# A change to a kernel

A Trainium2 kernel in Tile. Each change is traced through the code before it is run; then its result is given, and at the end why.

## The inputs

From the reference program:

~~~python
D_MODEL = 2048
BATCH = 1
SEQ = 256
DEPTH = 1
HEAD_DIM = 128
MIXER_HEADS = D_MODEL // 256
BRANCH_WIDTH = MIXER_HEADS * HEAD_DIM
N_BRANCHES = 3
FOX_HEADS = MIXER_HEADS
FOX_HEAD_DIM = HEAD_DIM
FOX_W = FOX_HEADS * FOX_HEAD_DIM
Q_BLOCK = 128
MLA_HEADS = MIXER_HEADS
MLA_Q_RANK = D_MODEL // 4
MLA_KV_RANK = D_MODEL // 4
MLA_NOPE_DIM = 128
MLA_ROPE_DIM = 64
MLA_V_DIM = 128
ROPE_THETA = 10000.0
GDN_HEADS = MIXER_HEADS
GDN_HEAD_DIM = HEAD_DIM
GDN_W = GDN_HEADS * GDN_HEAD_DIM
GDN_CONV = 4
GDN_CHUNK = 64
D_FF = 4 * D_MODEL
EPS = 1e-6
IN_SPLIT_SIZES = (FOX_W, FOX_W, FOX_W, FOX_HEADS,
                  MLA_Q_RANK, MLA_KV_RANK, MLA_ROPE_DIM,
                  3 * GDN_W, GDN_W, GDN_HEADS, GDN_HEADS,
                  N_BRANCHES * D_MODEL)
D_IN = sum(IN_SPLIT_SIZES)
kernel_name = 'hybrid_fox_mla_gdn_gated_parallel_block'
_drawn_inputs = setup_inputs
def setup_inputs(seed: int = 0) -> dict:
    key = jax.random.key(seed)
    ks = jax.random.split(key, 20)
    nrm = lambda k, shape, fan_in: jax.random.normal(k, shape, jnp.float32) * (fan_in ** -0.5)
    gain = lambda k, shape: 1.0 + 0.02 * jax.random.normal(k, shape, jnp.float32)
    dt = jnp.exp(jax.random.uniform(ks[10], (DEPTH, GDN_HEADS), jnp.float32,
                                    minval=math.log(1e-3), maxval=math.log(1e-1)))
    return {
        'x': jax.random.normal(ks[0], (BATCH, SEQ, D_MODEL), jnp.float32),
        'attn_norm': gain(ks[1], (DEPTH, D_MODEL)),
        'w_in': nrm(ks[2], (DEPTH, D_MODEL, D_IN), D_MODEL),
        'fox_fgate_bias': 2.0 + 0.5 * jax.random.normal(ks[3], (DEPTH, FOX_HEADS), jnp.float32),
        'mla_q_norm': gain(ks[4], (DEPTH, MLA_Q_RANK)),
        'mla_kv_norm': gain(ks[5], (DEPTH, MLA_KV_RANK)),
        'w_mla_uq': nrm(ks[6], (DEPTH, MLA_Q_RANK, MLA_HEADS, MLA_NOPE_DIM + MLA_ROPE_DIM), MLA_Q_RANK),
        'w_mla_ukv': nrm(ks[7], (DEPTH, MLA_KV_RANK, MLA_HEADS, MLA_NOPE_DIM + MLA_V_DIM), MLA_KV_RANK),
        'gdn_conv': nrm(ks[8], (DEPTH, GDN_CONV, 3 * GDN_W), GDN_CONV),
        'gdn_a_log': jnp.log(jax.random.uniform(ks[9], (DEPTH, GDN_HEADS), jnp.float32, minval=1.0, maxval=16.0)),
        'gdn_dt_bias': dt + jnp.log(-jnp.expm1(-dt)),
        'gdn_out_norm': gain(ks[11], (DEPTH, GDN_HEAD_DIM)),
        'w_branch': nrm(ks[12], (DEPTH, N_BRANCHES, BRANCH_WIDTH, D_MODEL), BRANCH_WIDTH),
        'w_out': nrm(ks[13], (DEPTH, D_MODEL, D_MODEL), D_MODEL),
        'mlp_norm': gain(ks[14], (DEPTH, D_MODEL)),
        'w_up': nrm(ks[15], (DEPTH, D_MODEL, D_FF), D_MODEL),
        'w_down': nrm(ks[16], (DEPTH, D_FF, D_MODEL), D_FF),
        'final_norm': gain(ks[17], (D_MODEL,)),
    }
def setup_inputs(seed=0):
    import zlib
    import numpy as np
    out = dict(_drawn_inputs(seed))
    spreads = {}
    factors = {'attn_norm': 4.028,
     'mla_q_norm': 24.116,
     'mla_kv_norm': 25.509,
     'gdn_out_norm': 21.669,
     'mlp_norm': 12.03,
     'final_norm': 22.374,
     'fox_fgate_bias': 2.991}
    for name, (base, spread) in spreads.items():
        noise = np.random.default_rng([zlib.crc32(name.encode()), seed]).standard_normal(out[name].shape)
        drawn = base * np.exp(spread * noise) if base else spread * noise
        out[name] = __import__('jax').numpy.asarray(drawn.astype(out[name].dtype))
    for name, factor in factors.items():
        out[name] = (out[name] * factor).astype(out[name].dtype)
    return out
~~~

## The kernel

This version passes the check below. Parts that the changes do not touch are left out, as marked.

~~~python
import math
from contextlib import ExitStack
from itertools import chain
import numpy as np
import concourse.bass as bass
import concourse.tile as tile
from concourse import mybir
from concourse._compat import with_exitstack
F32 = mybir.dt.float32
F32R = mybir.dt.float32r
I32 = mybir.dt.int32
AF = mybir.ActivationFunctionType
ALU = mybir.AluOpType
AX = mybir.AxisListType
P = 128
DM = 2048
S = 256
NH = 8
HD = 128
DFF = 8192
EPS = 1e-6
NEG = -1.0e30
C_FQ, C_FK, C_FV, C_FF = 0, 1024, 2048, 3072
C_CQ, C_CKV, C_KPE = 3080, 3592, 4104
C_GQKV, C_GZ, C_GB, C_GA, C_GATE = 4168, 7240, 8264, 8272, 8280
K_ID, K_U, K_MASK, K_M1, K_M2, K_COS, K_SIN, K_TI = 0, 128, 256, 512, 640, 768, 832, 896
K_W = K_TI + 512
WARM = 7
def shape_constants():
    c = np.zeros((P, K_W), np.float32)
    j = np.arange(P)
    c[:, K_ID:K_ID + P] = np.eye(P, dtype=np.float32)
    c[:, K_U:K_U + P] = (j[:, None] <= j[None, :])
    c[:, K_MASK + P:K_MASK + 2 * P] = np.where(j[None, :] > j[:, None], np.float32(-NEG), np.float32(0))
    b = j // 32
    c[:, K_M1:K_M1 + P] = (b[None, :] == b[:, None] + 1) & (b[:, None] % 2 == 0)
    c[:, K_M2:K_M2 + P] = (j[:, None] < 64) & (j[None, :] >= 64)
    inv = np.float32(10000.0) ** (-np.arange(0, 64, 2, dtype=np.float32) / np.float32(64))
    ang = np.arange(S, dtype=np.float32)[:, None] * inv[None, :].astype(np.float32)
    c[:, K_COS:K_COS + 64] = np.cos(ang).astype(np.float32).reshape(2, P, 32).transpose(1, 0, 2).reshape(P, 64)
    c[:, K_SIN:K_SIN + 64] = np.sin(ang).astype(np.float32).reshape(2, P, 32).transpose(1, 0, 2).reshape(P, 64)
    ti = np.zeros((2, 64, 16, 32), np.float32)
    for h in range(2):
        for k in range(16):
            ti[h, :, k, h * 16 + k] = 1.0
    c[:, K_TI:] = ti.reshape(P, 512)
    return c
@with_exitstack
def decoder_kernel(ctx: ExitStack, tc: tile.TileContext, x, attn_norm, w_in, fox_fgate_bias, mla_q_norm,
                   mla_kv_norm, w_mla_uq, w_mla_ukv, gdn_conv, gdn_a_log, gdn_dt_bias, gdn_out_norm,
                   w_branch, w_out, mlp_norm, w_up, w_down, final_norm, consts, out, dbg=None):
    nc = tc.nc
    V, A, PE, G = nc.vector, nc.scalar, nc.tensor, nc.gpsimd
    x, out = x[0], out[0]
    w_in, w_uq, w_ukv = w_in[0], w_mla_uq[0], w_mla_ukv[0]
    def pool(name, bufs, space=None):
        if space is None:
            return ctx.enter_context(tc.tile_pool(name=name, bufs=bufs))
        return ctx.enter_context(tc.tile_pool(name=name, bufs=bufs, space=space))
    cp = pool("cp", 1)
    wp = pool("wp", 4)
    mp = pool("mp", 1)
    tp = pool("tp", 3)
    sp = pool("sp", 1)
    pm = pool("pm", 4, bass.MemoryType.PSUM)
    px = pool("px", 4, bass.MemoryType.PSUM)
    dp = pool("dp", 1, bass.MemoryType.DRAM)
    cnt = [0]
    def nm(s):
        cnt[0] += 1
        return f"{s}_{cnt[0]}"
    def big(s, dt=F32, tag="m8"):
        return mp.tile([P, 2048], dt, tag=tag, name=nm(s), bufs=13 if tag == "m8" else 1)
    def t2(s="t2", dt=F32):
        return tp.tile([P, 512], dt, tag="t2", name=nm(s), bufs=8)
    def me(s):
        return tp.tile([P, 512], F32, tag="me", name=nm(s), bufs=3)
    def psx(s="px"):
        return px.tile([P, 512], F32, tag="px", name=nm(s))
    def small(shape, s="sm"):
        return sp.tile(shape, F32, tag=nm(s), name=nm(s))
    cst = cp.tile([P, K_W], F32, tag="cst", name="cst")
    nc.sync.dma_start(out=cst[:, 0:P], in_=consts[:, 0:P])
    ident = cst[:, K_ID:K_ID + P]
    U = cst[:, K_U:K_U + P]
    ones = cp.tile([P, P], F32, tag="ones", name="ones")
    V.memset(ones, 1.0)
    gv = [cp.tile([n, P], F32, tag=f"gv{n}", name=f"gv{n}") for n in (16, 24)]
    nc.scalar.dma_start(out=gv[0], in_=attn_norm[0].rearrange("(a p) -> a p", p=P))
    xs = [big(f"x{t}") for t in range(2)]
    def load_x(q):
        for t in range(2):
            nc.sync.dma_start(out=xs[t][:, q * 512:(q + 1) * 512], in_=x[t * P:(t + 1) * P, q * 512:(q + 1) * 512])
    load_x(0)
    for src, r, n in ((mlp_norm, 0, 16), (mla_q_norm, 16, 4), (mla_kv_norm, 20, 4)):
        nc.gpsimd.dma_start(out=gv[1][r:r + n, :], in_=src[0].rearrange("(a p) -> a p", p=P))
    nc.gpsimd.dma_start(out=cst[:, P:], in_=consts[:, P:])
    gcol = cp.tile([P, 40], F32, tag="gcol", name="gcol")
    warm = psx("warm")
    for _ in range(WARM):
        PE.matmul(warm[:, 0:P], lhsT=ones, rhs=ones, start=True, stop=True)
    def gains(g, c, n):
        p = psx("gv")
        PE.transpose(p[:, 0:n], gv[g], ident[0:n, 0:n])
        V.tensor_copy(out=gcol[:, c:c + n], in_=p[:, 0:n])
    gains(0, 0, 16)
    def transpose_pair(src, ct0, kt0, g0, H, L):
        pv = psx("tr").rearrange("p (a b) -> p a b", a=2)
        for a in range(2):
            for t in range(2):
                PE.transpose(pv[:, a, t * P:(t + 1) * P], src(t, ct0 + a), ident)
        for a in range(2):
            g = gcol[:, g0 + a:g0 + a + 1]
            hh = H(kt0 + a)
            A.activation(out=hh, in_=pv[:, a, :], func=AF.Copy, scale=g)
            V.scalar_tensor_tensor(out=L(kt0 + a), in0=pv[:, a, :], scalar=g, in1=hh.bitcast(F32),
                                   op0=ALU.mult, op1=ALU.subtract)
    def hl_pair(s):
        h = [big(s + "H", F32R).rearrange("p (k t) -> p k t", t=S) for _ in range(2)]
        l = [big(s + "L", F32R).rearrange("p (k t) -> p k t", t=S) for _ in range(2)]
        return (lambda k: h[k // 8][:, k % 8, :]), (lambda k: l[k // 8][:, k % 8, :]), h, l
    uH, uL, _, _ = hl_pair("u")
    def rsqrt_(dst, src, n, s):
        yi = small([P, n], s + "i")
        y = small([P, n], s + "y")
        t = small([P, n], s + "t")
        h = small([P, n], s + "h")
        V.tensor_scalar(out=yi.bitcast(I32), in0=src.bitcast(I32), scalar1=1, scalar2=None, op0=ALU.logical_shift_right)
        V.tensor_scalar(out=h, in0=src, scalar1=-0.5, scalar2=None, op0=ALU.mult)
        V.tensor_scalar(out=y.bitcast(I32), in0=yi.bitcast(I32), scalar1=-1, scalar2=0x5F3759DF, op0=ALU.mult, op1=ALU.add)
        for it in range(3):
            if n == 1:
                V.scalar_tensor_tensor(out=t, in0=y, scalar=h, in1=y, op0=ALU.mult, op1=ALU.mult)
            else:
                V.tensor_tensor(out=t, in0=y, in1=y, op=ALU.mult)
                V.tensor_tensor(out=t, in0=t, in1=h, op=ALU.mult)
            V.scalar_tensor_tensor(out=dst if it == 2 else y, in0=t, scalar=1.5, in1=y, op0=ALU.add, op1=ALU.mult)
    ssx = small([P, 2, 4], "ssx")
    def x_prep():
        for q in range(4):
            if q < 3:
                load_x(q + 1)
            for c in (4 * q, 4 * q + 2):
                transpose_pair(lambda t, k: xs[t][:, k * P:(k + 1) * P], c, c, c, uH, uL)
            yield
        for t in range(2):
            for q in range(4):
                j = t2("junk")
                A.activation(out=j, in_=xs[t][:, q * 512:(q + 1) * 512], func=AF.Square, accum_out=ssx[:, t, q:q + 1])
        rstd_of(ssx, 4, DM, "rx", rstd)
        gains(1, 16, 24)
        yield
    def rstd_of(ss, parts, n, s, r=None):
        m = small([P, 2], s + "m")
        V.tensor_reduce(out=m, in_=ss, axis=AX.X, op=ALU.add)
        V.tensor_scalar(out=m, in0=m, scalar1=1.0 / n, scalar2=EPS, op0=ALU.mult, op1=ALU.add)
        r = small([P, 2], s + "r") if r is None else r
        rsqrt_(r, m, 2, s)
        return r
    rstd = small([P, 2], "rstd")
    CK = 2
    def gemm(lhsH, lhsL, W, row0, KT, blocks, evac):
        for bi, (c0, n) in enumerate(blocks):
            ps = [pm.tile([P, 512], F32, tag="mm", name=nm("mm")) for _ in range(2)]
            for kc in range(0, KT, CK):
                raw = wp.tile([P, CK, 512], F32, tag="raw", name=nm("raw"), bufs=4)
                r0 = row0 + kc * P
                nc.sync.dma_start(out=raw[:, :, :n], in_=W[r0:r0 + CK * P, c0:c0 + n].rearrange("(k p) n -> p k n", p=P))
                wh = wp.tile([P, CK, 512], F32R, tag="wh", name=nm("wh"), bufs=3)
                wl = wp.tile([P, CK, 512], F32R, tag="wl", name=nm("wl"), bufs=3)
                A.copy(out=wh[:, :, :n], in_=raw[:, :, :n])
                V.tensor_tensor(out=wl[:, :, :n], in0=raw[:, :, :n], in1=wh[:, :, :n].bitcast(F32), op=ALU.subtract)
                for kk in range(CK):
                    k = kc + kk
                    for t in range(2):
                        sl = slice(t * P, (t + 1) * P)
                        last = k == KT - 1
                        PE.matmul(ps[t][:, :n], lhsT=lhsH(k)[:, sl], rhs=wh[:, kk, :n], start=(k == 0), stop=False)
                        PE.matmul(ps[t][:, :n], lhsT=lhsH(k)[:, sl], rhs=wl[:, kk, :n], start=False, stop=False)
                        PE.matmul(ps[t][:, :n], lhsT=lhsL(k)[:, sl], rhs=wh[:, kk, :n], start=False, stop=last)
                if kc + CK < KT:
                    yield
            for t in range(2):
                evac(bi, t, ps[t][:, :n])
            yield
    def run(*gens):
        for g in gens:
            for _ in g:
                pass
    def weave(main, side):
        for _ in main:
            next(side, None)
    def wait(n):
        return range(n)
    def until(gen, mark):
        for r in gen:
            yield
            if r == mark:
                return
    def w_cols(blocks, evac):
        return gemm(uH, uL, w_in, 0, 16, blocks, evac)
    def split_blocks(c0, c1):
        k = -(-(c1 - c0) // 512)
        w = -(-(c1 - c0) // (4 * k)) * 4
        r = []
        while c0 < c1:
            r.append((c0, min(w, c1 - c0)))
            c0 += w
        return r
    evc = [0]
    def scaled_evac(o, i, t):
        evc[0] += 1
        if evc[0] % 2:
            A.activation(out=o, in_=i, func=AF.Copy, scale=rstd[:, t:t + 1])
        else:
            V.tensor_scalar(out=o, in0=i, scalar1=rstd[:, t:t + 1], scalar2=None, op0=ALU.mult)
    def ev_copy(o, i):
        evc[0] += 1
        if evc[0] % 2:
            A.copy(out=o, in_=i)
        else:
            V.tensor_copy(out=o, in_=i)
    cw_r = cp.tile([96, P], F32, tag="cw_r", name="cw_r")
    cw = cp.tile([P, 96], F32, tag="cw", name="cw")
    vec = cp.tile([P, 24 + HD], F32, tag="vec", name="vec")
    dtb, alog, fbias, onorm = vec[:, 0:8], vec[:, 8:16], vec[:, 16:24], vec[:, 24:24 + HD]
    def load_vectors():
        nc.gpsimd.dma_start(out=cw_r, in_=gdn_conv[0].rearrange("j (c p) -> (j c) p", p=P))
        for src, o, n in ((gdn_dt_bias, 0, 8), (gdn_a_log, 8, 8), (fox_fgate_bias, 16, 8), (gdn_out_norm, 24, HD)):
            nc.gpsimd.dma_start(out=vec[:, o:o + n], in_=src.broadcast_to([P, n]))
        yield
        yield
        p = psx("cw")
        PE.transpose(p[:, 0:96], cw_r, ident[0:96, 0:96])
        V.tensor_copy(out=cw, in_=p[:, 0:96])
        yield
    def softplus_parts(z, n, s):
        ab = small([P, n], s + "a")
        V.scalar_tensor_tensor(out=ab, in0=z, scalar=-1.0, in1=z, op0=ALU.mult, op1=ALU.max)
        e = small([P, n], s + "e")
        A.activation(out=e, in_=ab, func=AF.Exp, scale=-1.0)
        d = small([P, n], s + "d")
        V.tensor_scalar(out=d, in0=e, scalar1=2.0, scalar2=None, op0=ALU.add)
        V.reciprocal(out=d, in_=d)
        r = small([P, n], s + "r")
        V.tensor_tensor(out=r, in0=e, in1=d, op=ALU.mult)
        r2 = small([P, n], s + "q")
        V.tensor_tensor(out=r2, in0=r, in1=r, op=ALU.mult)
        p = small([P, n], s + "p")
        V.tensor_scalar(out=p, in0=r2, scalar1=2.0 / 17, scalar2=2.0 / 15, op0=ALU.mult, op1=ALU.add)
        for k in (13, 11, 9, 7, 5, 3, 1):
            V.tensor_tensor(out=p, in0=p, in1=r2, op=ALU.mult)
            V.tensor_scalar(out=p, in0=p, scalar1=2.0 / k, scalar2=None, op0=ALU.add)
        V.tensor_tensor(out=p, in0=p, in1=r, op=ALU.mult)
        return p, e
    def bc(ap, n):
        return ap.unsqueeze(2).broadcast_to(list(ap.shape) + [n])
    def attention(logits, bias, vtile, o):
        blk = (slice(0, P), slice(P, 384))
        pp, pT = {}, {}
        def weights(h):
            ps = psx("lg")
            logits(h, ps)
            sl = t2("sl")[:, 0:384]
            p = t2("pp")[:, 0:384]
            st = tp.tile([P, 6], F32, tag="st", name=nm("st"), bufs=6)
            for t, r in enumerate(blk):
                V.tensor_tensor_reduce(out=sl[:, r], in0=ps[:, r], in1=bias(h, t), scale=1.0, scalar=3.0e38,
                                       op0=ALU.add, op1=ALU.min, accum_out=st[:, t:t + 1])
            for t, r in enumerate(blk):
                A.activation(out=p[:, r], in_=sl[:, r], func=AF.Exp, scale=-1.0, bias=st[:, t:t + 1], accum_out=st[:, 2 + t:3 + t])
            V.reciprocal(out=st[:, 4:6], in_=st[:, 2:4])
            for t, r in enumerate(blk):
                V.tensor_scalar(out=p[:, r], in0=p[:, r], scalar1=st[:, 4 + t:5 + t], scalar2=None, op0=ALU.mult)
            pp[h] = p
        def turn(h):
            pt = psx("pT")
            for b in range(3):
                PE.transpose(pt[:, b * P:(b + 1) * P], pp[h][:, b * P:(b + 1) * P], ident)
            pT[h] = t2("pT")[:, 0:384]
            A.copy(out=pT[h], in_=pt[:, 0:384])
        def values(h):
            po = psx("po")
            hs = slice(h * P, (h + 1) * P)
            PE.matmul(po[:, 0:S], lhsT=vtile[:, 0, hs], rhs=pT[h][:, 0:S], start=True, stop=False)
            PE.matmul(po[:, P:S], lhsT=vtile[:, 1, hs], rhs=pT[h][:, S:384], start=False, stop=True)
            A.copy(out=o[:, h, :], in_=po[:, 0:S])
        for i in range(NH + 4):
            if i < NH:
                weights(i)
            if 0 <= i - 2 < NH:
                turn(i - 2)
            if 0 <= i - 4 < NH:
                values(i - 4)
            yield
    spilled = {}
    def spill(o, s):
        d = dp.tile([P, 2048], F32, tag=s, name=s)
        nc.gpsimd.dma_start(out=d, in_=o.rearrange("p h t -> p (h t)"))
        return d
    lat = big("lat", tag="m8a").rearrange("p (t c) -> p t c", t=2)
    latk = sp.tile([P, 2, 72], F32, tag="latk", name="latk")
    blocks = split_blocks(C_FF, C_GQKV)
    def lat_evac(bi, t, ps):
        c0, n = blocks[bi]
        for a, b, d in ((C_FF, C_CQ, latk[:, t, 0:8]), (C_CQ, C_KPE, lat[:, t, :]), (C_KPE, C_GQKV, latk[:, t, 8:72])):
            lo, hi = max(a, c0), min(b, c0 + n)
            if lo < hi:
                scaled_evac(d[:, lo - a:hi - a], ps[:, lo - c0:hi - c0], t)
    def latent(off, gain0, s):
        ss = small([P, 2, 1], s + "ss")
        for t in range(2):
            j = t2("junk")
            A.activation(out=j, in_=lat[:, t, off:off + 512], func=AF.Square, accum_out=ss[:, t, :])
        r = rstd_of(ss, 1, 512, s)
        cn = [t2(s + "n") for _ in range(2)]
        for t in range(2):
            V.tensor_scalar(out=cn[t], in0=lat[:, t, off:off + 512], scalar1=r[:, t:t + 1], scalar2=None, op0=ALU.mult)
        yield
        HL = big("cHL", F32R).rearrange("p (a k t) -> p a k t", a=2, k=4)
        H, L = HL[:, 0], HL[:, 1]
        for c in range(0, 4, 2):
            transpose_pair(lambda t, k: cn[t][:, k * P:(k + 1) * P], c, c, gain0 + c, lambda k: H[:, k, :], lambda k: L[:, k, :])
        prep.append((H, L))
        yield
    cos = cst[:, K_COS:K_COS + 64].rearrange("p (t j) -> p t j", t=2)
    sin = cst[:, K_SIN:K_SIN + 64].rearrange("p (t j) -> p t j", t=2)
    def load_split(src, n):
        r = []
        for k in range(2):
            raw = wp.tile([P, CK, 512], F32, tag="raw", name=nm("raw"), bufs=4)
            src(raw, k)
            wh = wp.tile([P, CK, 512], F32R, tag="wh", name=nm("wh"), bufs=3)
            wl = wp.tile([P, CK, 512], F32R, tag="wl", name=nm("wl"), bufs=3)
            A.copy(out=wh, in_=raw)
            V.tensor_tensor(out=wl, in0=raw, in1=wh.bitcast(F32), op=ALU.subtract)
            r.append((wh, wl))
        return r
    def by_token(w, H, L, t):
        ps = psx("bt")
        for k in range(4):
            wh, wl = w[k // 2]
            sl = slice(t * P, (t + 1) * P)
            PE.matmul(ps, lhsT=H[:, k, sl], rhs=wh[:, k % 2, :], start=(k == 0), stop=False)
            PE.matmul(ps, lhsT=H[:, k, sl], rhs=wl[:, k % 2, :], start=False, stop=False)
            PE.matmul(ps, lhsT=L[:, k, sl], rhs=wh[:, k % 2, :], start=False, stop=(k == 3))
        return ps
# ... lines 348 to 362 left out
    def w_rows(w, k, h0, h1, d0, d1):
        return w[k * S:(k + 1) * S, h0:h1, d0:d1].rearrange("(k p) h d -> p k h d", p=P)
    def load_heads(w, h0, h1, d0, d1):
        def f(raw, k):
            d = raw.rearrange("p k (h d) -> p k h d", h=h1 - h0)
            for kk in range(2):
                r0 = k * S + kk * P
                nc.sync.dma_start(out=d[:, kk], in_=w[r0:r0 + P, h0:h1, d0:d1])
        return load_split(f, 512)
    def rope(dst, src, t, nh):
        c = cos[:, t, :].unsqueeze(1).broadcast_to([P, nh, 32])
        s = sin[:, t, :].unsqueeze(1).broadcast_to([P, nh, 32])
        a, b = (z.rearrange("p (h j) -> p h j", j=32)[:, 0:nh, :] for z in (lambda q: (q[:, 0:256], q[:, 256:512]))(t2("ro")))
        x1, x2 = src[:, :, 0:32], src[:, :, 32:64]
        V.tensor_tensor(out=a, in0=x1, in1=c, op=ALU.mult)
        V.tensor_tensor(out=b, in0=x2, in1=s, op=ALU.mult)
        V.tensor_tensor(out=dst[:, :, 0:32], in0=a, in1=b, op=ALU.subtract)
        a, b = (z.rearrange("p (h j) -> p h j", j=32)[:, 0:nh, :] for z in (lambda q: (q[:, 0:256], q[:, 256:512]))(t2("ro")))
        V.tensor_tensor(out=a, in0=x2, in1=c, op=ALU.mult)
        V.tensor_tensor(out=b, in0=x1, in1=s, op=ALU.mult)
        V.tensor_tensor(out=dst[:, :, 32:64], in0=a, in1=b, op=ALU.add)
# ... lines 384 to 387 left out
    def mla_prep():
        pk = psx("pk")
        for t in range(2):
            kr = tp.tile([P, 2, 64], F32, tag="kr", name=nm("kr"), bufs=2)
            rope(kr[:, 0:1, :], latk[:, t, 8:72].unsqueeze(1), t, 1)
            V.tensor_copy(out=kr[:, 1, :], in_=kr[:, 0, :])
            PE.transpose(pk[:, t * P:(t + 1) * P], kr.rearrange("p a b -> p (a b)"), ident)
        V.tensor_copy(out=kpT, in_=pk[:, 0:S])
        yield
        yield from latent(512, 36, "kv")
        yield from latent(0, 32, "cq")
# ... lines 399 to 424 left out
    def mla():
# ... lines 426 to 434 left out
        def logits(h, ps):
            r = slice(64 * (h % 2), 64 * (h % 2) + 64)
            PE.matmul(ps[:, 0:P], lhsT=qnT[:, h, 0:P], rhs=knT[:, h, 0:P], start=True, stop=False)
            PE.matmul(ps[:, 0:P], lhsT=qpT[r, h // 2, 0:P], rhs=kpT[r, 0:P], start=False, stop=True)
            PE.matmul(ps[:, P:384], lhsT=qnT[:, h, P:], rhs=knT[:, h, :], start=True, stop=False)
            PE.matmul(ps[:, P:384], lhsT=qpT[r, h // 2, P:], rhs=kpT[r, :], start=False, stop=True)
        yield
        yield from attention(logits, lambda h, t: cst[:, K_MASK + P:K_MASK + S] if t == 0 else cst[:, K_MASK:K_MASK + S], vt, o)
        spilled["mla"] = spill(o, "om_d")
        yield
# ... lines 445 to 447 left out
    def fox_evac_at(b0):
        return lambda bi, t, ps: fox_evac(bi + b0, t, ps)
    def fox_evac(bi, t, ps):
        if bi >= 4:
# ... lines 452 to 464 left out
    def fox_decay():
# ... lines 466 to 469 left out
        lp, _ = softplus_parts(zf, 16, "sf")
# ... lines 471 to 473 left out
        pc = psx("fc")
        PE.matmul(pc[:, 0:16], lhsT=U, rhs=nl, start=True, stop=False)
        PE.matmul(pc[:, 8:16], lhsT=ones, rhs=nl[:, 0:8], start=False, stop=True)
        yield
        ncum = small([P, 16], "ncum")
# ... lines 479 to 482 left out
        rT = sp.tile([16, P], F32, tag="frT", name="frT")
        V.tensor_scalar(out=rT, in0=pr[0:16, 0:P], scalar1=-1.0, scalar2=None, op0=ALU.mult)
        fd = dp.tile([8, 2, P], F32, tag="fd", name="fd")
# ... lines 486 to 491 left out
    def fox():
        ncum, rows = fx["ncum"], fx["rows"]
        o = big("of").rearrange("p (h t) -> p h t", t=S)
        def logits(h, ps):
            PE.matmul(ps[:, 0:P], lhsT=fqT[:, h, 0:P], rhs=fkT[:, h, 0:P], start=True, stop=True)
            PE.matmul(ps[:, P:384], lhsT=fqT[:, h, P:], rhs=fkT[:, h, :], start=True, stop=True)
        def bias(h, t):
            n = P if t == 0 else S
            b = t2("fb")[:, 0:n]
            V.scalar_tensor_tensor(out=b, in0=rows[:, h, 0:n], scalar=ncum[:, t * 8 + h:t * 8 + h + 1],
                                   in1=(cst[:, K_MASK + P:K_MASK + S] if t == 0 else cst[:, K_MASK:K_MASK + S]),
                                   op0=ALU.add, op1=ALU.add)
            return b
# ... lines 505 to 544 left out
    def gz_evac_at(blocks):
        def f(bi, t, ps):
            c0, n = blocks[bi]
            z0, z1 = c0 - C_GZ, min(c0 + n, C_GB) - C_GZ
            A.activation(out=zg[:, t, z0:z1], in_=ps[:, 0:z1 - z0], func=AF.Silu, scale=rstd[:, t:t + 1])
            if c0 + n > C_GB:
                V.tensor_scalar(out=gba[:, t, :], in0=ps[:, z1 - z0:n], scalar1=rstd[:, t:t + 1], scalar2=None, op0=ALU.mult)
        return f
    zblocks = split_blocks(C_GZ, C_GATE)
    def gdn():
# ... lines 555 to 577 left out
        pc = psx("pc")
        PE.matmul(pc[:, 0:16], lhsT=U, rhs=glf, start=True, stop=True)
        PE.matmul(pc[:, 16:24], lhsT=ones, rhs=glf[:, 0:8], start=True, stop=True)
        gc = small([P, 24], "gc")
        V.tensor_copy(out=gc, in_=pc[:, 0:24])
# ... lines 583 to 585 left out
        gcT = sp.tile([16, P], F32, tag="gcT", name="gcT")
        V.tensor_copy(out=gcT, in_=pr[0:16, 0:P])
        gcd = dp.tile([16 * P], F32, tag="gcd", name="gcd")
        nc.gpsimd.dma_start(out=gcd.rearrange("(a b) -> a b", a=16), in_=gcT)
        E = big("E")
# ... lines 591 to 593 left out
        for _ in wait(2):
# ... lines 595 to 605 left out
        for g in range(2):
# ... lines 607 to 609 left out
            for h in range(4):
                for w in range(2):
                    for t in range(2):
                        c = w * 16 + t * 8 + g * 4 + h
                        PE.matmul(pn[:, c:c + 1], lhsT=sq[:, h, w, t * P:(t + 1) * P], rhs=ones[:, 0:1], start=True, stop=True)
        yield
        nrm = small([P, 32], "nrm")
# ... lines 617 to 627 left out
        XT = Ev
        AT = big("AT").rearrange("p (u i) -> p u i", u=16)
        for t in range(2):
            for g in range(4):
                pg = psx("pg").rearrange("p (h w i) -> p h w i", h=2, w=2)
                for hh in range(2):
                    h = 2 * g + hh
                    kk = kq[h // 4]
                    PE.matmul(pg[:, hh], lhsT=kk[:, h % 4, 0, t * P:(t + 1) * P], rhs=kk[:, h % 4, :, t * P:(t + 1) * P], start=True, stop=True)
                u0 = t * 8 + 2 * g
                V.tensor_tensor(out=AT[:, u0:u0 + 2, :], in0=pg[:, :, 1, :], in1=Ev[:, u0:u0 + 2, :], op=ALU.mult)
# ... lines 639 to 642 left out
        nd = dp.tile([4, 16, 32, 32], F32, tag="nd", name="nd")
        for b in range(4):
            nc.gpsimd.dma_start(out=nd[b].rearrange("u j i -> j u i"), in_=XT[32 * b:32 * b + 32, :, 32 * b:32 * b + 32])
        for _ in wait(3):
            yield
        NT = big("NT", tag="m8a")
        Nb = NT[:, 0:1024].rearrange("p (j i) -> p j i", j=32)
        T = NT[:, 1024:1536].rearrange("p (c i) -> p c i", c=16)
        for hf in range(2):
            nc.gpsimd.dma_start(out=Nb[64 * hf:64 * hf + 64], in_=nd.rearrange("b u j i -> (b u) j i"))
        for _ in wait(3):
# ... lines 654 to 664 left out
        td = dp.tile([P, 16, 32], F32, tag="td", name="td")
        nc.gpsimd.dma_start(out=td, in_=T)
        DT = big("DT")
        G.memset(DT, 0.0)
        DT = DT.rearrange("p (u i) -> p u i", u=16)
        for _ in wait(2):
# ... lines 671 to 676 left out
        for _ in wait(6):
            yield
        def halves(f, s):
            r = []
            for g in range(2):
                p = psx(s).rearrange("p (u i) -> p u i", u=8)
                for k in range(8):
                    f(p[:, k, :], 8 * g + k)
                r.append((slice(8 * g, 8 * g + 8), p))
            return r
        def b16(s, tag="m8"):
            return big(s, tag=tag).rearrange("p (u i) -> p u i", u=16)
        D, OD, O = b16("D"), b16("OD"), b16("O", "m8a")
# ... lines 690 to 695 left out
        def part(ap, lv, b):
            if lv == 0:
                return ap.rearrange("p u (a b c) -> p u a b c", a=2, b=2)[:, :, :, b, :]
            return ap[:, :, 64 * b:64 * b + 64]
        def view(p, lv):
            return p.rearrange("p u (a c) -> p u a c", a=2) if lv == 0 else p
        for lv, off in enumerate((K_M1, K_M2)):
# ... lines 703 to 706 left out
            yield
            for us, p in halves(lambda o, u: PE.matmul(o, lhsT=O[:, u, :], rhs=part(D[:, u:u + 1, :], lv, 0)[:, 0], start=True, stop=True), "pO"):
                A.copy(out=part(OD[:, us, :], lv, 0), in_=view(p, lv))
            yield
            yield
            if lv == 0:
                for us, p in halves(lambda o, u: PE.matmul(o, lhsT=DT[:, u, :], rhs=part(OD[:, u:u + 1, :], lv, 0)[:, 0], start=True, stop=True), "pD1"):
                    d = part(D[:, us, :], lv, 0)
                    V.tensor_tensor(out=d, in0=d, in1=view(p, lv), op=ALU.add)
            for us, p in halves(lambda o, u: PE.matmul(o, lhsT=OD[:, u, :], rhs=part(DT[:, u:u + 1, :], lv, 1)[:, 0], start=True, stop=True), "pD2"):
                d = part(DT[:, us, :], lv, 1)
                V.tensor_tensor(out=d, in0=d, in1=view(p, lv), op=ALU.add)
# ... lines 719 to 728 left out
        R = vtok.rearrange("p t (h d) -> p (t h) d", d=HD)
# ... lines 730 to 732 left out
        def quad(f, s):
            p = psx(s).rearrange("p (u i) -> p u i", u=4)
            for k in range(4):
                f(p[:, k, :], k)
            return p
        def q4(s):
            return t2(s).rearrange("p (u d) -> p u d", u=4)
        for t in range(2):
            qs, vv = {}, {}
            gu = [(g, t * 8 + 4 * g, slice(t * 8 + 4 * g, t * 8 + 4 * g + 4)) for g in range(2)]
            if t == 1:
                for g, u0, u in gu:
                    p = quad(lambda o, k: PE.matmul(o, lhsT=kq[g][:, k, 0, P:], rhs=S1[:, 4 * g + k, :], start=True, stop=True), "kS")
                    ks = q4("ks")
                    V.tensor_tensor(out=ks, in0=p, in1=bc(ex[:, u], P), op=ALU.mult)
# ... lines 748 to 750 left out
            for g, u0, u in gu:
                p = quad(lambda o, k: PE.matmul(o, lhsT=DT[:, u0 + k, :], rhs=R[:, u0 + k, :], start=True, stop=True), "Y")
                vv[g] = q4("vv")
                V.tensor_tensor(out=vv[g], in0=p, in1=bc(s[:, u], P), op=ALU.mult)
            yield
            yield
            if t == 0:
                for g, u0, u in gu:
                    ve = q4("ve")
                    V.tensor_tensor(out=ve, in0=vv[g], in1=bc(ex[:, u], P), op=ALU.mult)
                    yield
                    p = quad(lambda o, k: PE.matmul(o, lhsT=kt0[:, 4 * g + k, :], rhs=ve[:, k, :], start=True, stop=True), "S1")
                    A.copy(out=S1[:, 4 * g:4 * g + 4, :], in_=p)
            for g, u0, u in gu:
                if t == 1:
                    p = quad(lambda o, k: PE.matmul(o, lhsT=kq[g][:, k, 1, P:], rhs=S1[:, 4 * g + k, :], start=True, stop=True), "qS")
                    qs = q4("qs")
                    V.tensor_tensor(out=qs, in0=p, in1=bc(ex[:, u], P), op=ALU.mult)
                p = quad(lambda o, k: PE.matmul(o, lhsT=AT[:, u0 + k, :], rhs=vv[g][:, k, :], start=True, stop=True), "oo")
                if t == 0:
                    ev_copy(og[:, u, :], p)
# ... lines 772 to 791 left out
        H = big("ogH", F32R).rearrange("p (h t) -> p h t", t=S)
        L = big("ogL", F32R).rearrange("p (h t) -> p h t", t=S)
        for t in range(2):
            for g in range(2):
                p = quad(lambda o, k: PE.transpose(o, og[:, t * 8 + 4 * g + k, :], ident), "oT")
                hh = H[:, 4 * g:4 * g + 4, t * P:(t + 1) * P]
                A.copy(out=hh, in_=p)
# ... lines 799 to 801 left out
    gd = dp.tile([S, 3 * DM], F32, tag="gd", name="gd")
    def gates(b0, b1):
        def gate_evac(bi, t, ps):
            e = me("ge")
            scaled_evac(e, ps, t)
            nc.gpsimd.dma_start(out=gd[t * P:(t + 1) * P, (b0 + bi) * 512:(b0 + bi + 1) * 512], in_=e)
        return w_cols([(C_GATE + i * 512, 512) for i in range(b0, b1)], gate_evac)
# ... lines 809 to 823 left out
    delta = gdn()
    weave(w_cols(g_cols[0:4], lambda bi, t, ps: gqkv_evac(bi, t, ps)), until(delta, "decays"))
    weave(w_cols(g_cols[4:6], lambda bi, t, ps: gqkv_evac(bi + 4, t, ps)), delta)
    weave(gates(0, 12), delta)
    run(delta)
    def split_o(d, s):
        H = big(s + "H", F32R).rearrange("p (h t) -> p h t", t=S)
        L = big(s + "L", F32R).rearrange("p (h t) -> p h t", t=S)
        o = big(s)
        nc.sync.dma_start(out=o, in_=d)
        o = o.rearrange("p (h t) -> p h t", t=S)
        A.copy(out=H, in_=o)
        V.tensor_tensor(out=L, in0=o, in1=H.bitcast(F32), op=ALU.subtract)
        return H, L
    oH, oL = zip(split_o(spilled["fox"], "of"), split_o(spilled["mla"], "om"), o_gdn)
    def to_hl(src, H, L, n, t):
        pt = psx("hl").rearrange("p (a t) -> p a t", a=4)
        for a in range(4):
            PE.transpose(pt[:, a, :], src[:, a * P:(a + 1) * P], ident)
        r = slice((n % 2) * 4, (n % 2) * 4 + 4)
        c = slice(t * P, (t + 1) * P)
        h = H[n // 2][:, r, c]
        A.copy(out=h, in_=pt)
        V.tensor_tensor(out=L[n // 2][:, r, c], in0=pt, in1=h.bitcast(F32), op=ALU.subtract)
    mH, mL, mHt, mLt = hl_pair("m")
    for n in range(4):
        acc = [t2("acc") for _ in range(2)]
        for b in range(3):
            def evac(bi, t, ps, b=b, n=n, acc=acc):
                g = t2("gate")
                nc.gpsimd.dma_start(out=g, in_=gd[t * P:(t + 1) * P, b * DM + n * 512:b * DM + (n + 1) * 512])
                A.activation(out=g, in_=g, func=AF.Sigmoid)
                if b == 0:
                    V.tensor_tensor(out=acc[t], in0=ps, in1=g, op=ALU.mult)
                else:
                    V.tensor_tensor(out=g, in0=ps, in1=g, op=ALU.mult)
                    V.tensor_tensor(out=acc[t], in0=acc[t], in1=g, op=ALU.add)
                if b == 2:
                    to_hl(acc[t], mHt, mLt, n, t)
            run(gemm(lambda k, b=b: oH[b][:, k, :], lambda k, b=b: oL[b][:, k, :], w_branch[0, b], 0, 8, [(n * 512, 512)], evac))
    x2 = [big(f"xx{t}") for t in range(2)]
    for t in range(2):
# ... lines 866 to 868 left out
    def out_evac(n, t, ps):
        xb = x2[t][:, n * 512:(n + 1) * 512]
        V.tensor_tensor(out=xb, in0=ps, in1=xb, op=ALU.add)
        j = t2("junk")
        A.activation(out=j, in_=xb, func=AF.Square, accum_out=ss2[:, t, n:n + 1])
        if t == 1:
            for a in range(0, 4, 2):
                transpose_pair(lambda tt, k: x2[tt][:, k * P:(k + 1) * P], n * 4 + a, n * 4 + a, 16 + n * 4 + a, hH, hL)
    run(gemm(mH, mL, w_out[0], 0, 16, [(n * 512, 512) for n in range(4)], out_evac))
    r2 = rstd_of(ss2, 4, DM, "r2")
# ... lines 879 to 885 left out
        def up_evac(n, t, ps):
            r = t2("r")
            A.activation(out=r, in_=ps, func=AF.Relu)
            V.tensor_tensor(out=r, in0=r, in1=r, op=ALU.mult)
            to_hl(r, dHt, dLt, n, t)
        run(gemm(hH, hL, w_up[0], 0, 16, [(c * 2048 + n * 512, 512) for n in range(4)], up_evac))
        def down_evac(n, t, ps):
            xb = x2[t][:, n * 512:(n + 1) * 512]
            V.scalar_tensor_tensor(out=xb, in0=ps, scalar=r2s[:, t:t + 1], in1=xb, op0=ALU.mult, op1=ALU.add)
            if c == 3:
                j = t2("junk")
                A.activation(out=j, in_=xb, func=AF.Square, accum_out=ss3[:, t, n:n + 1])
# ... lines 898 to 904 left out
    for q in range(4):
        wh = big("lH", F32R, "m8a" if q == 3 else "m8").rearrange("p (k n) -> p k n", k=4)
        wl = big("lL", F32R, "m8b" if q == 3 else "m8").rearrange("p (k n) -> p k n", k=4)
        for kc in range(0, 4, CK):
            raw = wp.tile([P, CK, 512], F32, tag="raw", name=nm("raw"), bufs=4)
            r0 = 3 * 2048 + (4 * q + kc) * P
            nc.sync.dma_start(out=raw, in_=w_down[0][r0:r0 + CK * P, 1536:].rearrange("(k p) n -> p k n", p=P))
            A.copy(out=wh[:, kc:kc + CK, :], in_=raw)
            V.tensor_tensor(out=wl[:, kc:kc + CK, :], in0=raw, in1=wh[:, kc:kc + CK, :].bitcast(F32), op=ALU.subtract)
        parts.append((wh, wl))
    for t in range(2):
        ps = pm.tile([P, 512], F32, tag="mm", name=nm("mm"))
# ... lines 917 to 931 left out
        V.tensor_scalar(out=x2[t][:, 512:1536], in0=x2[t][:, 512:1536], scalar1=r, scalar2=None, op0=ALU.mult)
        nc.sync.dma_start(out=rows[:, 512:1536], in_=x2[t][:, 512:1536])
        V.scalar_tensor_tensor(out=xb, in0=xb, scalar=r, in1=fg[:, 1536:], op0=ALU.mult, op1=ALU.mult)
        nc.sync.dma_start(out=rows[:, 1536:], in_=xb)
_INS = ['x', 'attn_norm', 'w_in', 'fox_fgate_bias', 'mla_q_norm', 'mla_kv_norm', 'w_mla_uq', 'w_mla_ukv',
        'gdn_conv', 'gdn_a_log', 'gdn_dt_bias', 'gdn_out_norm', 'w_branch', 'w_out', 'mlp_norm', 'w_up',
        'w_down', 'final_norm']
def kernel(**inputs):
# ... lines 940 to 944 left out
    for name, a in given:
        a = np.ascontiguousarray(a)
        arrays[f"in_{name}_dram"] = a
        args.append(nc.dram_tensor(f"in_{name}_dram", a.shape, mybir.dt.from_np(a.dtype), kind="ExternalInput").ap())
    args.append(nc.dram_tensor("out_0_dram", (1, S, DM), F32, kind="ExternalOutput").ap())
    with tile.TileContext(nc, schedule_with_timeline_sim=True) as tc:
        decoder_kernel(tc, *args)
    r = _run(nc, [arrays], core_ids=[0])
    return r.results[0]["out_0_dram"]
~~~

## The check

Each version is built for the chip and then run in the instruction-level simulator with its race detector on. The run must end, and the outputs must be finite and agree with the reference within bounds. A version can fail by a data race, a semaphore race, a deadlock, NaN or inf, wrong values, a read of memory that it has not written, or a refusal by the build. The simulator fills memory that was never written with NaN and refuses most reads of bytes that still belong to an earlier tile. Tile gives a tile its slot at its first write; tiles of one tag take their slots in the order in which the code first writes them, while other ready work may be reordered; a deadlock over slots is found when the kernel is built. The race detector takes semaphore waits and drains, with what follows from them, as order. Queue order serves between TensorE's matmuls and transposes, except in the row-tile case below; on another engine it does not order a compute instruction's write after an earlier compute instruction's read, whatever the distance. It also counts as data races, when nothing orders them, two engines on one PSUM bank and 32-partition quadrant, reads included; two matmuls from different row tiles of one tiling mode into one bank and quadrant; and two Pool instructions in which different Q7 cores both read or both write the same 16 partitions, the cores being counted from each operand's start partition. A wait on an engine's compute instruction covers its earlier compute instructions. Most reads of SBUF or PSUM bytes last written under another tensor's name are refused, padding included.

## Change 1, to the kernel above

~~~diff
--- before.py
+++ after.py
@@ -25,7 +25,7 @@
 C_GQKV, C_GZ, C_GB, C_GA, C_GATE = 4168, 7240, 8264, 8272, 8280
 K_ID, K_U, K_MASK, K_M1, K_M2, K_COS, K_SIN, K_TI = 0, 128, 256, 512, 640, 768, 832, 896
 K_W = K_TI + 512
-WARM = 7
+WARM, WARM2 = 7, 0
 def shape_constants():
     c = np.zeros((P, K_W), np.float32)
     j = np.arange(P)
@@ -90,15 +90,17 @@
     xs = [big(f"x{t}") for t in range(2)]
     def load_x(q):
         for t in range(2):
-            nc.sync.dma_start(out=xs[t][:, q * 512:(q + 1) * 512], in_=x[t * P:(t + 1) * P, q * 512:(q + 1) * 512])
+            nc.sync.dma_start(out=xs[t][:, q * S:(q + 1) * S], in_=x[t * P:(t + 1) * P, q * S:(q + 1) * S])
     load_x(0)
     for src, r, n in ((mlp_norm, 0, 16), (mla_q_norm, 16, 4), (mla_kv_norm, 20, 4)):
         nc.gpsimd.dma_start(out=gv[1][r:r + n, :], in_=src[0].rearrange("(a p) -> a p", p=P))
     nc.gpsimd.dma_start(out=cst[:, P:], in_=consts[:, P:])
     gcol = cp.tile([P, 40], F32, tag="gcol", name="gcol")
     warm = psx("warm")
-    for _ in range(WARM):
-        PE.matmul(warm[:, 0:P], lhsT=ones, rhs=ones, start=True, stop=True)
+    def keep_warm(n):
+        for _ in range(n):
+            PE.matmul(warm[:, 0:P], lhsT=ones, rhs=ones, start=True, stop=True)
+    keep_warm(WARM)
     def gains(g, c, n):
         p = psx("gv")
         PE.transpose(p[:, 0:n], gv[g], ident[0:n, 0:n])
@@ -137,12 +139,14 @@
             V.scalar_tensor_tensor(out=dst if it == 2 else y, in0=t, scalar=1.5, in1=y, op0=ALU.add, op1=ALU.mult)
     ssx = small([P, 2, 4], "ssx")
     def x_prep():
-        for q in range(4):
-            if q < 3:
+        for q in range(8):
+            if q < 7:
                 load_x(q + 1)
-            for c in (4 * q, 4 * q + 2):
-                transpose_pair(lambda t, k: xs[t][:, k * P:(k + 1) * P], c, c, c, uH, uL)
-            yield
+            transpose_pair(lambda t, k: xs[t][:, k * P:(k + 1) * P], 2 * q, 2 * q, 2 * q, uH, uL)
+            if q == 0:
+                keep_warm(WARM2)
+            if q < 7:
+                yield
         for t in range(2):
             for q in range(4):
                 j = t2("junk")
~~~

### Trace

1. The diff, in order.
   - `WARM = 7` becomes `WARM, WARM2 = 7, 0`: two module constants.
   - `load_x(q)` moves columns `q * S:(q + 1) * S` (S = 256) of both `xs` tiles instead of 512, on the sync queue.
   - The warm-up loop becomes `keep_warm(n)`, called with 7. It writes `warm[:, 0:P]`, a PSUM tile of tag "px".
   - `x_prep` runs eight trips of one `transpose_pair` (tags "px", `uH`, `uL`) instead of four trips of two. It calls `keep_warm(WARM2)` at q = 0 and does not yield at q = 7.

2. Constants. `WARM2` is a module global and is 0, so `range(0)` emits nothing at q = 0. `keep_warm` closes over `warm`, `ones` and `PE`, all bound before the call. `ones` is written by `V.memset(ones, 1.0)`. The first call emits the same seven matmuls, each with `start=True`, into the same 128 columns. Does the later call extend the life of the `warm` slot among the 4 "px" slots? With zero matmuls there is no later access, so the tile is released after the seventh matmul, as before.

3. Load ranges. q = 0 writes columns 0:256, q = 1 writes 256:512, q = 4 writes 1024:1280, q = 7 writes 1792:2048. The eight pieces tile 2048 exactly, and the DRAM slice has the same width. Each DMA is [128, 256] fp32, 1 KiB per partition, out of a row of `x`, so source and destination shapes match. `load_x(0)` stands before `x_prep`; trips 0 to 6 issue `load_x(1)` to `load_x(7)`; the guard `if q < 7` prevents a `load_x(8)` that would run past the row. All sixteen DMAs are emitted.

4. Transposes against loads. `transpose_pair(src, 2 * q, 2 * q, 2 * q, uH, uL)` reads `xs[t][:, k * P:(k + 1) * P]` for k = 2q and 2q + 1, hence columns 256q to 256q + 256. At q = 0 that is 0:256, at q = 3 it is 768:1024, at q = 7 it is 1792:2048. Each range is exactly the piece loaded one trip earlier, so no transpose is emitted before its load. The gain is `gcol[:, 2q + a]`, columns 0 to 15, written by `gains(0, 0, 16)` beforehand. The outputs are `uH(2q)`, `uH(2q + 1)` and the matching `uL`; over eight trips k runs 0 to 15 once each. The old trips covered the pairs 4q and 4q + 2, which is the same sequence of eight calls.

5. Statistics. Does an `AF.Square` over `xs[t][:, q * 512:(q + 1) * 512]` now read a half that has not been loaded? Each one spans two pieces, for instance 1536:2048 spans pieces 6 and 7. `load_x(7)` is emitted in trip 6, and the squares are emitted after trip 7, so both writers precede the read in the text and the generated waits cover both. `ssx` is still [P, 2, 4], all eight cells filled. The inner loop variable `q` shadows the outer one only after the outer loop has ended. The lambda passed as `src` binds `xs`, `t` and `k` and is used at once, so no late binding occurs.

6. Yields. Formerly there were four yields after the trips and one after `rstd_of` and `gains(1, 16, 24)`, so five. Now there are seven after trips 0 to 6 and one at the end, so eight. Tile tracks dependencies in the order of the code, so a consumer emitted before its producer reads unwritten memory. The question is whether `gemm` can now be emitted ahead of `uH` or `rstd`.

7. `gemm` with KT = 16 and CK = 2 has eight chunks; chunk i uses k = 2i and 2i + 1. It yields after chunks 0 to 6, and the eighth chunk runs straight on into `evac`, which reads `rstd`. The lines that drive `x_prep` (809 to 823) are left out. Two natural drivers are consistent with `weave` and with the passing code:
   - Prime the side once, then weave `gemm` with `x_prep` as the side. Priming writes k 0, 1; chunk 0 reads k 0, 1; the side writes k 2, 3; chunk 1 reads k 2, 3; a middle trip: chunk 4 reads k 8, 9 written after chunk 3. After chunk 6 the side performs q = 7 (k 14, 15) and continues into `rstd_of`; chunk 7 reads k 14, 15 and its `evac` reads `rstd`, already emitted.
   - Weave `x_prep` as main with `gemm` as side: trip i writes k 2i and 2i + 1 and chunk i follows. The eighth main step does q = 7 and `rstd`, then chunk 7 with its `evac`.
   An unprimed `weave(gemm, x_prep)` would have read `uH(0)` before any write in the passing version as well, so it is not the driver. Under both orders above the missing yield at q = 7 is what puts `rstd` ahead of the first evacuation; the fit is exact.

8. Later work on the same side generator. If something such as `load_vectors` is chained behind `x_prep`, it starts three steps later. Its consumers are in left-out lines, so the exact margin cannot be shown; a block is eight steps and the fox part has several blocks.

9. Slots and queues. "px" still receives eight "tr" tiles, then "gv", in one order; each is read by its own Scalar and Vector operations and freed. The eight "junk" tiles use the 8 slots of "t2" and depend on no later consumer. `xs`, `uH` and `uL` still take six of the 13 "m8" slots. On the sync queue `load_x(q + 1)` needs no slot release, because the `xs` tiles are live already; the weight DMAs wait for "raw" slots freed by copies and subtractions. Chunk i's matmuls need x piece i, whose load is emitted ahead of chunk i's raw tile, so no cycle over slots appears.

10. Engine rules. Transposes are full 128 by 128, so no new row tile arises. `transpose_pair` is unchanged: both engines' reads of the PSUM tile keep their tracked order. Arithmetic is the same set of operations on the same data, so values do not move.

11. Weighing. No printed line shows a fault. The riskiest access is chunk 7's `lhsH(14)` together with the read of `rstd` in the first evacuation; it is closed by `if q < 7: yield`, which joins q = 7 and `rstd_of` in one step ahead of that chunk. The residual doubt is the hidden driver, where a read of unwritten `uH` or `rstd` would be the first failure. The forecast is a pass.

Verdict before the run: it passes the check (chance of passing: 90 in 100).

### Result

The version passed the check.

## Why change 1 passed

A near version read memory that it had not written, or went out of bounds:

~~~text
RuntimeError: Attempt to read data for sbuf tensor rstd_12_115 (id: 18) accessed memory that's uninitialized
~~~

From that version to this one:

~~~diff
--- before.py
+++ after.py
@@ -26,5 +26,5 @@
 K_ID, K_U, K_MASK, K_M1, K_M2, K_COS, K_SIN, K_TI = 0, 128, 256, 512, 640, 768, 832, 896
 K_W = K_TI + 512
-WARM, WARM2 = 12, 8
+WARM, WARM2 = 7, 0
 def shape_constants():
     c = np.zeros((P, K_W), np.float32)
@@ -146,5 +146,6 @@
             if q == 0:
                 keep_warm(WARM2)
-            yield
+            if q < 7:
+                yield
         for t in range(2):
             for q in range(4):
~~~

The easiest break was the first `evac` of a block running before `rstd` is written. `gemm` with KT = 16 and CK = 2 makes eight chunks and yields after a chunk only `if kc + CK < KT`, so the eighth chunk runs straight into `evac`, whose evacuation scales by `rstd[:, t:t + 1]`. `x_prep` now has eight trips, and `rstd_of(ssx, 4, DM, "rx", rstd)` follows them. With `if q < 7:` before the `yield`, trip 7 and `rstd_of` fall in one step, emitted ahead of the eighth chunk.

The near version yielded after trip 7 too, so `rstd_of` came one step later, after the chunk that evacuates. Its message names `rstd_12_115` as uninitialized, which fits. The other differing line, `WARM, WARM2`, only changes matmuls into `warm` and does not touch `rstd`. The reading instruction is not named; an evacuation of the first woven block is likely, its driver being in left-out lines. The old four-trip loop had slack: five yields in all, so `rstd` was written well before the eighth chunk.

The rule comes from the code and the message: Tile takes dependencies in the order the code writes instructions, so a reader emitted before its writer gets no wait and finds unwritten bytes. The remaining loads match: each `transpose_pair` reads exactly the 256 columns its piece loaded.

On a chip. No chip run of this version is shown, and a pass in the simulator leaves that open.

The trace in hindsight. The forecast was right. Step 7, with the yield count of step 6, decided it: eight chunks against eight steps, with `rstd` joined to the last. Step 7 inferred the driver from left-out lines, and step 8 left the later side work open for the same reason; the pass shows that neither broke this version in the simulator. The near version's failure fits both driver orders of step 7, so it confirms the role of the missing yield without telling which driver is used. The ordering of slots in step 9 also stands, since the build found no cycle.

To carry over. When a side generator woven with `gemm` is split into more steps, recount its yields against the chunks, and check that values read in `evac` are emitted before the last chunk, which runs into `evac` without a yield.
